# Second-build engine reordering: modulation broadcasts moved ahead of the sublayer-boundary chains, and both streams' chains tidied

A Trainium2 kernel in Tile, reviewed for correctness before it was run.

## The reference

~~~python
import math
import jax, jax.numpy as jnp
from jax import lax
import numpy as np
D_MODEL = 1024
BATCH = 1
SEQ = 256
DEPTH = 2
N_MIXERS = 2
N_LAYERS_A = (DEPTH + 1) // 2
N_LAYERS_B = DEPTH // 2
D_FF = 2752
FFN_HALF = 0.5
ROPE_THETA = 500000.0
ROT_FRAC = 4
Q_BLOCK = 128
EPS = 1e-6
N_MOD = 9
A_HEADS = 16
A_HEAD_DIM = 64
A_KV_DIM = 64
IDX_HEADS = 8
IDX_DIM = 64
TOPK_MAX = 256
A_Q = A_HEADS * A_HEAD_DIM
A_IN = A_Q + 2 * A_KV_DIM + IDX_HEADS * IDX_DIM + IDX_DIM + IDX_HEADS
B_HEADS = 8
B_HEAD_DIM = 64
B_V_DIM = 2 * B_HEAD_DIM
B_QK = 2 * B_HEADS * B_HEAD_DIM
B_IN = 2 * B_QK + B_HEADS * B_V_DIM
kernel_name = "hybrid_dsa_diffattn_macaron_adaln"
def rmsnorm(x, g):
    xf = x.astype(jnp.float32)
    y = xf * lax.rsqrt(jnp.mean(xf * xf, axis=-1, keepdims=True) + EPS)
    return (y * g.astype(jnp.float32)).astype(x.dtype)
def modulate(h, shift, scale):
    return h * (1.0 + scale[:, None, :]) + shift[:, None, :]
def swiglu(h, w_gate, w_up, w_down):
    return (jax.nn.silu(h @ w_gate) * (h @ w_up)) @ w_down
def rope_tables(positions, head_dim):
    rot = head_dim // ROT_FRAC
    inv = ROPE_THETA ** (-jnp.arange(0, rot, 2, dtype=jnp.float32) / rot)
    ang = positions.astype(jnp.float32)[..., None] * inv
    return jnp.cos(ang), jnp.sin(ang)
def apply_rope(x, cos, sin):
    half = cos.shape[-1]
    rot = 2 * half
    shp = cos.shape[:2] + (1,) * (x.ndim - 3) + (half,)
    cos = cos.reshape(shp)
    sin = sin.reshape(shp)
    x1 = x[..., :half].astype(jnp.float32)
    x2 = x[..., half:rot].astype(jnp.float32)
    xr = jnp.concatenate([x1 * cos - x2 * sin, x2 * cos + x1 * sin], axis=-1)
    return jnp.concatenate([xr.astype(x.dtype), x[..., rot:]], axis=-1)
def dsa_mixer(h, w_in, w_out, cos, sin):
    B, S, _ = h.shape
    top_k = min(TOPK_MAX, S // 4)
    proj = h @ w_in
    o1 = A_Q
    o2 = o1 + A_KV_DIM
    o3 = o2 + A_KV_DIM
    o4 = o3 + IDX_HEADS * IDX_DIM
    o5 = o4 + IDX_DIM
    q = apply_rope(proj[..., :o1].reshape(B, S, A_HEADS, A_HEAD_DIM), cos, sin)
    k = apply_rope(proj[..., o1:o2], cos, sin)
    v = proj[..., o2:o3]
    qi = apply_rope(proj[..., o3:o4].reshape(B, S, IDX_HEADS, IDX_DIM), cos, sin)
    ki = apply_rope(proj[..., o4:o5], cos, sin)
    wi = proj[..., o5:].astype(jnp.float32) * (IDX_HEADS ** -0.5 * IDX_DIM ** -0.5)
    ki32 = ki.astype(jnp.float32)
    key_pos = jnp.arange(S)
    scale = A_HEAD_DIM ** -0.5
    gather = jax.vmap(lambda arr, ids: arr[ids])
    def block(i):
        start = i * Q_BLOCK
        t = start + jnp.arange(Q_BLOCK)
        q_b = lax.dynamic_slice_in_dim(q, start, Q_BLOCK, axis=1)
        qi_b = lax.dynamic_slice_in_dim(qi, start, Q_BLOCK, axis=1)
        wi_b = lax.dynamic_slice_in_dim(wi, start, Q_BLOCK, axis=1)
        logits = jnp.einsum('bthd,bsd->bths', qi_b.astype(jnp.float32), ki32)
        score = jnp.einsum('bth,bths->bts', wi_b, jax.nn.relu(logits))
        causal = key_pos[None, :] <= t[:, None]
        score = jnp.where(causal[None], score, -jnp.inf)
        _, idx = lax.top_k(score, top_k)
        k_sel = gather(k, idx).astype(jnp.float32)
        v_sel = gather(v, idx).astype(jnp.float32)
        s = jnp.einsum('bthd,btkd->bhtk', q_b.astype(jnp.float32), k_sel) * scale
        valid = idx <= t[None, :, None]
        s = jnp.where(valid[:, None], s, -jnp.inf)
        p = jax.nn.softmax(s, axis=-1)
        o = jnp.einsum('bhtk,btkd->bthd', p, v_sel)
        return o.reshape(B, Q_BLOCK, A_HEADS * A_KV_DIM).astype(h.dtype)
    out = lax.map(block, jnp.arange(S // Q_BLOCK))
    out = jnp.transpose(out, (1, 0, 2, 3)).reshape(B, S, A_HEADS * A_KV_DIM)
    return out @ w_out
def diff_mixer(h, w_in, w_out, lam, subln_g, cos, sin, layer_idx):
    B, S, _ = h.shape
    lam_init = 0.8 - 0.6 * math.exp(-0.3 * layer_idx)
    proj = h @ w_in
    q = apply_rope(proj[..., :B_QK].reshape(B, S, 2, B_HEADS, B_HEAD_DIM), cos, sin)
    k = apply_rope(proj[..., B_QK:2 * B_QK].reshape(B, S, 2, B_HEADS, B_HEAD_DIM), cos, sin)
    v = proj[..., 2 * B_QK:].reshape(B, S, B_HEADS, B_V_DIM)
    lam32 = lam.astype(jnp.float32)
    lam_val = (jnp.exp(jnp.sum(lam32[0] * lam32[1])) - jnp.exp(jnp.sum(lam32[2] * lam32[3]))
               + lam_init)
    k32 = k.astype(jnp.float32)
    v32 = v.astype(jnp.float32)
    key_pos = jnp.arange(S)
    scale = B_HEAD_DIM ** -0.5
    def block(i):
        start = i * Q_BLOCK
        t = start + jnp.arange(Q_BLOCK)
        q_b = lax.dynamic_slice_in_dim(q, start, Q_BLOCK, axis=1).astype(jnp.float32)
        s = jnp.einsum('btchd,bschd->bchts', q_b, k32) * scale
        causal = key_pos[None, :] <= t[:, None]
        s = jnp.where(causal, s, -jnp.inf)
        p = jax.nn.softmax(s, axis=-1)
        a = p[:, 0] - lam_val * p[:, 1]
        o = jnp.einsum('bhts,bshe->bthe', a, v32)
        o = rmsnorm(o, subln_g) * (1.0 - lam_init)
        return o.reshape(B, Q_BLOCK, B_HEADS * B_V_DIM).astype(h.dtype)
    out = lax.map(block, jnp.arange(S // Q_BLOCK))
    out = jnp.transpose(out, (1, 0, 2, 3)).reshape(B, S, B_HEADS * B_V_DIM)
    return out @ w_out
def setup_inputs(seed: int = 0) -> dict:
    key = jax.random.key(seed)
    ks = jax.random.split(key, 18)
    f32 = jnp.float32
    def nrm(k, shape, fan_in, scale=1.0):
        return jax.random.normal(k, shape, f32) * (scale * fan_in ** -0.5)
    x = jax.random.normal(ks[0], (BATCH, SEQ, D_MODEL), f32)
    c = jax.random.normal(ks[1], (BATCH, D_MODEL), f32)
    offsets = jax.random.randint(ks[2], (BATCH, 1), 0, 1024, dtype=jnp.int32)
    positions = offsets + jnp.arange(SEQ, dtype=jnp.int32)[None, :]
    return {
        "x": x,
        "c": c,
        "positions": positions,
        "ada_w": nrm(ks[3], (DEPTH, D_MODEL, N_MOD * D_MODEL), D_MODEL, 0.5),
        "ada_b": 0.02 * jax.random.normal(ks[4], (DEPTH, N_MOD * D_MODEL), f32),
        "pre_norm": 1.0 + 0.05 * jax.random.normal(ks[5], (DEPTH, 3, D_MODEL), f32),
        "post_norm": 1.0 + 0.05 * jax.random.normal(ks[6], (DEPTH, 3, D_MODEL), f32),
        "ffn_w_gate": nrm(ks[7], (DEPTH, 2, D_MODEL, D_FF), D_MODEL),
        "ffn_w_up": nrm(ks[8], (DEPTH, 2, D_MODEL, D_FF), D_MODEL),
        "ffn_w_down": nrm(ks[9], (DEPTH, 2, D_FF, D_MODEL), D_FF),
        "dsa_w_in": nrm(ks[10], (N_LAYERS_A, D_MODEL, A_IN), D_MODEL),
        "dsa_w_out": nrm(ks[11], (N_LAYERS_A, A_HEADS * A_KV_DIM, D_MODEL), A_HEADS * A_KV_DIM),
        "diff_w_in": nrm(ks[12], (N_LAYERS_B, D_MODEL, B_IN), D_MODEL),
        "diff_w_out": nrm(ks[13], (N_LAYERS_B, B_HEADS * B_V_DIM, D_MODEL), B_HEADS * B_V_DIM),
        "diff_lambda": 0.1 * jax.random.normal(ks[14], (N_LAYERS_B, 4, B_HEAD_DIM), f32),
        "diff_subln": 1.0 + 0.05 * jax.random.normal(ks[15], (N_LAYERS_B, B_V_DIM), f32),
    }
def reference(x, c, positions, ada_w, ada_b, pre_norm, post_norm, ffn_w_gate, ffn_w_up,
              ffn_w_down, dsa_w_in, dsa_w_out, diff_w_in, diff_w_out, diff_lambda, diff_subln):
    cos, sin = rope_tables(positions, A_HEAD_DIM)
    cond = jax.nn.silu(c)
    for i in range(DEPTH):
        mod = cond @ ada_w[i] + ada_b[i]
        sh0, sc0, g0, sh1, sc1, g1, sh2, sc2, g2 = jnp.split(mod, N_MOD, axis=-1)
        h = modulate(rmsnorm(x, pre_norm[i, 0]), sh0, sc0)
        y = swiglu(h, ffn_w_gate[i, 0], ffn_w_up[i, 0], ffn_w_down[i, 0])
        x = x + FFN_HALF * g0[:, None, :] * rmsnorm(y, post_norm[i, 0])
        h = modulate(rmsnorm(x, pre_norm[i, 1]), sh1, sc1)
        j = i // N_MIXERS
        if i % N_MIXERS == 0:
            y = dsa_mixer(h, dsa_w_in[j], dsa_w_out[j], cos, sin)
        else:
            y = diff_mixer(h, diff_w_in[j], diff_w_out[j], diff_lambda[j], diff_subln[j],
                           cos, sin, i)
        x = x + g1[:, None, :] * rmsnorm(y, post_norm[i, 1])
        h = modulate(rmsnorm(x, pre_norm[i, 2]), sh2, sc2)
        y = swiglu(h, ffn_w_gate[i, 1], ffn_w_up[i, 1], ffn_w_down[i, 1])
        x = x + FFN_HALF * g2[:, None, :] * rmsnorm(y, post_norm[i, 2])
    return x
_drawn_inputs = setup_inputs
def setup_inputs(seed=0):
    import zlib
    import numpy as np
    out = dict(_drawn_inputs(seed))
    spreads = {}
    factors = {}
    for name, (base, spread) in spreads.items():
        noise = np.random.default_rng([zlib.crc32(name.encode()), seed]).standard_normal(out[name].shape)
        drawn = base * np.exp(spread * noise) if base else spread * noise
        out[name] = __import__('jax').numpy.asarray(drawn.astype(out[name].dtype))
    for name, factor in factors.items():
        out[name] = (out[name] * factor).astype(out[name].dtype)
    return out
~~~

## The kernel before

This version passed the check below.

Parts that the change does not touch are left out, as marked.

~~~python
import math
from contextlib import ExitStack
import concourse.bass as bass
import concourse.tile as tile
from concourse import mybir
from concourse._compat import with_exitstack
F32 = mybir.dt.float32
F32R = mybir.dt.float32r
I32 = mybir.dt.int32
AF = mybir.ActivationFunctionType
OP = mybir.AluOpType
AX = mybir.AxisListType
PSUM = bass.MemoryType.PSUM
D = 1024
DFF = 2752
EPS = 1e-6
EPS_COL = 0.032
INV_FREQ = [500000.0 ** (-i / 16.0) for i in range(0, 16, 2)]
NEG = -1e30
LAM_INIT = 0.8 - 0.6 * math.exp(-0.3 * 1)
HALF = 480
JOINT = [[960, 512], [1472, 512], [1984, 512], [2496, 256]]
LAG = 5
WBUFS = 7
RAWBUFS = 5
URGENT = 300
LAGX = 2
LAGN = 3
FDEL = [1, 3]
SETUP = [54, 60]
APRI = 0
TPRI = [200, 200]
BGSTART = [29, 2, 0, 0, 0, 4]
BGEND = [2, 2, 6, 5, 6, 0]
PEJ = [3, 2, 2, 3]
PIECES = [(i * 256, 256) for i in range(4)]
BIGBUFS = 11
MODBUFS = 5
EARLY = 3
BGCUM = [20, 24, 40, 55, 60, 64]
def bcast_rows(ap, n):
    return bass.AP(tensor=ap.tensor, offset=ap.offset, ap=[[0, 128], [1, n]])
@with_exitstack
def trunk(ctx, tc, x, c, positions, ada_w, ada_b, pre_norm, post_norm, ffn_w_gate, ffn_w_up,
          ffn_w_down, dsa_w_in, dsa_w_out, diff_w_in, diff_w_out, diff_lambda, diff_subln, out, draft=None):
    nc = tc.nc
    consts = ctx.enter_context(tc.tile_pool(name="consts", bufs=1))
    wpool = ctx.enter_context(tc.tile_pool(name="wpool", bufs=WBUFS))
    rawp = ctx.enter_context(tc.tile_pool(name="rawp", bufs=RAWBUFS))
    actp = ctx.enter_context(tc.tile_pool(name="actp", bufs=1))
    tmpp = ctx.enter_context(tc.tile_pool(name="tmpp", bufs=4))
    small = ctx.enter_context(tc.tile_pool(name="small", bufs=2))
    psum = ctx.enter_context(tc.tile_pool(name="psum", bufs=1, space=PSUM))
    def urgent():
        return tc.high_priority(offset=URGENT)
    def tmp(name, shape=(128, 1024), dt=F32):
        return tmpp.tile(list(shape), dt, name=name, tag="tmp")
    def big(name, shape, dt=F32):
        return actp.tile(list(shape), dt, name=name, tag="big", bufs=BIGBUFS)
    def acc_tile(name):
        return psum.tile([128, 2, 512], F32, name=name, tag="acc", bufs=2)
    def tr_tile(name):
        return psum.tile([128, 4, 128], F32, name=name, tag="tr", bufs=2)
    def s_tile(name):
        return psum.tile([128, 4, 128], F32, name=name, tag="sc", bufs=2)
    def half(hf):
        return slice(hf * 512, (hf + 1) * 512)
    def flat(t):
        return t.rearrange("p a b -> p (a b)")
    HT = consts.tile([128, 2, 2, 8, 128], F32R, name="HT")
    crow = consts.tile([128, 8], F32, name="crow")
    nc.sync.dma_start(crow, c.rearrange("o (p j) -> (o p) j", j=8))
    X = []
    for t in range(2):
        xt = consts.tile([128, D + 2], F32, name=f"x{t}")
        nc.vector.memset(xt[:, D:D + 2], EPS_COL)
        X.append(xt)
    epsc = consts.tile([128, 1], F32, name="epsc")
    nc.vector.memset(epsc, EPS)
    jp = tmp("jp", (128, 128), I32)
    nc.gpsimd.iota(jp, pattern=[[1, 128]], base=0, channel_multiplier=-1)
    ident = consts.tile([128, 128], F32, name="ident")
    nc.vector.tensor_scalar(ident, jp, 0.0, None, op0=OP.is_equal)
    negc = consts.tile([128, 256], F32, name="negc")
    nc.vector.memset(negc[:, 0:128], 0.0)
    nc.vector.tensor_scalar(negc[:, 128:256], jp, 0.0, -NEG, op0=OP.is_gt, op1=OP.mult)
    ones = consts.tile([128, 128], F32, name="ones")
    nc.vector.memset(ones, 1.0)
    onesr = consts.tile([128, 128], F32R, name="onesr")
    nc.vector.tensor_copy(onesr, ones)
    mhalf = consts.tile([128, 8], F32, name="mhalf")
    nc.vector.memset(mhalf, -0.5)
    scond = consts.tile([128, 8], F32, name="scond")
    nc.scalar.activation(scond, crow, AF.Silu)
    cos2 = consts.tile([128, 2, 16], F32, name="cos2")
    sin2 = consts.tile([128, 2, 16], F32, name="sin2")
    lamneg = consts.tile([128, 1], F32, name="lamneg")
    sublnc = consts.tile([128, 1], F32, name="sublnc")
    def setup_rope():
        pi = small.tile([128, 2], I32, name="pi", bufs=1)
        nc.sync.dma_start(pi, positions.rearrange("o (t p) -> p (o t)", p=128))
        pf = small.tile([128, 2], F32, name="pf", bufs=1)
        nc.vector.tensor_copy(pf, pi)
        invf = small.tile([128, 8], F32, name="invf", bufs=1)
        for i in range(8):
            nc.vector.memset(invf[:, i:i + 1], INV_FREQ[i])
        ang = small.tile([128, 2, 8], F32, name="ang", bufs=1)
        for t in range(2):
            nc.vector.tensor_scalar(ang[:, t, :], invf, pf[:, t:t + 1], None, op0=OP.mult)
        kk = small.tile([128, 2, 8], F32, name="kk", bufs=1)
        magic = 12582912.0
        nc.vector.tensor_scalar(kk, ang, 1.0 / (2 * math.pi), magic, op0=OP.mult, op1=OP.add)
        nc.vector.tensor_scalar(kk, kk, magic, None, op0=OP.subtract)
        c1 = 6.28125
        c2 = math.floor((2 * math.pi - c1) * 2 ** 19) / 2 ** 19
        c3 = 2 * math.pi - c1 - c2
        for cc in (c1, c2, c3):
            nc.vector.scalar_tensor_tensor(ang, kk, -cc, ang, op0=OP.mult, op1=OP.add)
        nc.vector.tensor_scalar(ang, ang, math.pi, -math.pi, op0=OP.min, op1=OP.max)
        an = small.tile([128, 2, 8], F32, name="an", bufs=1)
        nc.vector.tensor_scalar(an, ang, -1.0, None, op0=OP.mult)
        nc.vector.tensor_tensor(an, an, ang, op=OP.max)
        nc.vector.tensor_scalar(an, an, -1.0, math.pi / 2, op0=OP.mult, op1=OP.add)
        nc.scalar.activation(sin2[:, :, 8:16], ang, AF.Sin)
        nc.scalar.activation(cos2[:, :, 0:8], an, AF.Sin)
        nc.vector.tensor_copy(cos2[:, :, 8:16], cos2[:, :, 0:8])
        nc.vector.tensor_scalar(sin2[:, :, 0:8], sin2[:, :, 8:16], -1.0, None, op0=OP.mult)
    def setup_diff():
        lb = small.tile([128, 4, 64], F32, name="lb", bufs=1)
        nc.sync.dma_start(lb.rearrange("p a b -> p (a b)"), bcast_rows(diff_lambda, 256))
        pr = small.tile([128, 2, 64], F32, name="lpr", bufs=1)
        nc.vector.tensor_tensor(pr, lb[:, 0:4:2, :], lb[:, 1:4:2, :], op=OP.mult)
        sm = small.tile([128, 2], F32, name="lsm", bufs=1)
        nc.vector.tensor_reduce(sm, pr, AX.X, OP.add)
        nc.scalar.activation(sm, sm, AF.Exp)
        nc.vector.tensor_tensor(lamneg, sm[:, 1:2], sm[:, 0:1], op=OP.subtract)
        nc.vector.tensor_scalar(lamneg, lamneg, -LAM_INIT, None, op0=OP.add)
        nc.sync.dma_start(sublnc, diff_subln.rearrange("o d -> d o"))
        nc.vector.tensor_scalar(sublnc, sublnc, 1.0 - LAM_INIT, None, op0=OP.mult)
    blocks = []
    block_of = []
    def add_matrix(w, k_tot, c0, n, r0=0):
        for k0 in range(0, k_tot, 256):
            rows = min(256, k_tot - k0)
            for j in range((rows + 127) // 128):
                block_of.append((len(blocks), j))
            blocks.append((w, r0 + k0, rows, c0, n, False))
    def add_joint(w, c0, n):
        rows = 128 * 1024 // n
        for k0 in range(0, D, rows):
            block_of.append((len(blocks), 0))
            blocks.append((w, k0, rows, c0, n, True))
    def add_ffn(l, s):
        gate, up, down = ffn_w_gate[l, s], ffn_w_up[l, s], ffn_w_down[l, s]
        if (l, s) == (0, 0):
            for k0 in range(0, D, 256):
                b = len(blocks)
                block_of.extend([(b, 0), (b + 1, 0), (b, 1), (b + 1, 1)])
                blocks.append((gate, k0, 256, 0, 2 * HALF, False))
                blocks.append((up, k0, 256, 0, HALF, False))
            add_matrix(up, D, HALF, HALF)
        else:
            add_matrix(gate, D, 0, 2 * HALF)
            add_matrix(up, D, 0, 2 * HALF)
        for c0, n in JOINT:
            add_joint(gate, c0, n)
            add_joint(up, c0, n)
        add_matrix(down, 2 * HALF, 0, D)
        add_matrix(down, DFF - 2 * HALF, 0, D, r0=2 * HALF)
    OPENS = {}
    def opens():
        for i in range((EARLY + 1) // 2):
            OPENS[len(blocks) + i] = i
    add_ffn(0, 0)
    opens()
    add_matrix(dsa_w_in[0], D, 1024, 712)
    add_matrix(dsa_w_in[0], D, 0, 1024)
    add_matrix(dsa_w_out[0], D, 0, 1024)
    opens()
    add_ffn(0, 1)
    opens()
    add_ffn(1, 0)
    opens()
    add_matrix(diff_w_in[0], D, 1024, 1024)
    add_matrix(diff_w_in[0], D, 0, 1024)
    add_matrix(diff_w_in[0], D, 2048, 1024)
    add_matrix(diff_w_out[0], D, 0, 1024)
    opens()
    add_ffn(1, 1)
    W = {}
    MARK = {"free": set(), "early": set(), "chain": {}, "out": {}}
    def free(ins):
        MARK["free"].add(ins.ins.name)
    def early(ins):
        MARK["early"].add(ins.ins.name)
    def link(t, n, part, ins):
        if 0 < n < 6:
            MARK["chain"].setdefault((t, n), []).append((str(ins.ins.engine), part, ins.ins.name))
    def halves_of(raw, hl):
        free(nc.scalar.copy(hl[0], raw))
        free(nc.vector.tensor_tensor(hl[1], raw, hl[0].bitcast(F32), op=OP.subtract))
    def make_block(b):
        w, k0, rows, c0, n, joint = blocks[b]
        src = w[k0:k0 + rows, c0:c0 + n]
        if joint:
            raw = rawp.tile([128, rows // 128, n], F32, name="raw", tag="raw")
            nc.sync.dma_start(raw, src.rearrange("(j p) n -> p j n", p=128))
            hl = wpool.tile([128, 2, rows // 128, n], F32R, name="wj", tag="whl")
            halves_of(raw, (hl[:, 0], hl[:, 1]))
            return [(hl[:, 0], hl[:, 1])]
        raw = rawp.tile([128, 2, 1024], F32, name="raw", tag="raw")
        full = rows // 128
        rest = rows - full * 128
        nc.sync.dma_start(raw[:, 0:full, 0:n], src[0:full * 128].rearrange("(j p) n -> p j n", p=128))
        if rest:
            for p in (0, 64):
                nc.sync.dma_start(raw[p:p + 64, full, 0:n], src[full * 128:rows])
        made = []
        for j in range(full + (1 if rest else 0)):
            r = 128 if j < full else rest
            if draft and b in OPENS and 2 * OPENS[b] + j < EARLY:
                hi, lo = (big(name, (128, 1024), F32R) for name in ("whi", "wlo"))
                mark = early
            else:
                hl = wpool.tile([128, 2, 1024], F32R, name="whl", tag="whl")
                hi, lo = hl[:, 0], hl[:, 1]
                mark = free
            mark(nc.scalar.copy(hi[:, 0:n], raw[:, j, 0:n]))
            mark(nc.vector.tensor_tensor(lo[0:r, 0:n], raw[0:r, j, 0:n], hi[0:r, 0:n].bitcast(F32), op=OP.subtract))
            made.append((hi, lo))
        return made
    def weight(i):
        b, j = block_of[i]
        if b not in W:
            W[b] = make_block(b)
        return W[b][j]
    pos = [0, 0]
    def mm(t, acc, a_hl, k, halves, first, last, rows=128):
        w = weight(pos[t])
        pos[t] += 1
# ... lines 241 to 243 left out
        if rows == 128:
            steps = ((hi, 0, 128), (hi, 1, 128), (lo, 0, 128))
        else:
            steps = ((a_hl[:, 0, k, :], 0, 128), (hi, 1, rows))
        for lhs, part, r in steps:
            c0 = 0
            for hf, n in enumerate(halves):
                seq.append((hf, lhs, w[part][0:r, c0:c0 + n], n))
                c0 += n
        if last:
            seq.sort(key=lambda m: m[0])
        seen = set()
        for i, (hf, lhs, rhs, n) in enumerate(seq):
            ins = nc.tensor.matmul(acc[:, hf, 0:n], lhs, rhs, start=(first and hf not in seen),
                                   stop=(last and i % 3 == 2))
            seen.add(hf)
        return ins
    def mm_joint(acc, k0, n, first, last):
        w = weight(pos[0])
        pos[0] += 1
# ... lines 264 to 267 left out
        for j in range(kt):
            for b in range(nb):
                for i, (wp, hp) in enumerate(((0, 0), (0, 1), (1, 0))):
                    nc.tensor.matmul(a[:, b, :], w[wp][:, j, b * 128:(b + 1) * 128], HT[:, :, hp, k0 + j, :],
                                     start=(first and j == 0 and i == 0 and b % 2 == 0),
                                     stop=(last and j == kt - 1 and i == 2), skip_group_check=True)
    MOD = {}
    def mod_tile(n, name):
        MOD.setdefault(n, {})[name] = t = consts.tile([128, D], F32, name=name, tag="mod", bufs=MODBUFS)
        return t
    def ada_items(n, part):
        l, s = divmod(n, 3)
        c0 = (3 * s + part) * D
        box = {}
        def begin():
            box["a"] = a = mod_tile(n, ("sh", "g", "pg")[part])
            nc.gpsimd.memset(a, 0.0)
            nc.sync.dma_start(a[0:1, :], ada_b[l:l + 1, c0:c0 + 1024])
        def go(i):
            raw = rawp.tile([128, 2, 1024], F32, name="araw", tag="raw")
            nc.sync.dma_start(raw, ada_w[l, :, c0:c0 + 1024].rearrange("(p j) n -> p j n", j=8)[:, 2 * i:2 * i + 2, :])
            a = box["a"]
            with tc.high_priority(offset=APRI):
                for j in range(2):
                    free(nc.vector.scalar_tensor_tensor(a, raw[:, j, :], scond[:, 2 * i + j:2 * i + j + 1], a,
                                                        op0=OP.mult, op1=OP.add))
        def end():
            a = box["a"]
            hl = rawp.tile([128, 2, 1024], F32R, name="ahl", tag="raw")
            if part:
                pb = tmp("pnb")
                nc.sync.dma_start(pb, bcast_rows((post_norm if part == 2 else pre_norm)[l, s], D))
            nc.scalar.copy(hl[:, 0, :], a)
            nc.vector.tensor_tensor(hl[:, 1, :], a, hl[:, 0, :].bitcast(F32), op=OP.subtract)
            m = a
            for hf in range(2):
                sl = half(hf)
                ps = tr_tile("ps_m")
                nc.tensor.matmul(flat(ps), onesr, hl[:, 0, sl], start=True, stop=False)
                nc.tensor.matmul(flat(ps), onesr, hl[:, 1, sl], start=False, stop=True)
                if part == 0:
                    nc.scalar.copy(m[:, sl], flat(ps))
                elif part == 1:
                    nc.vector.scalar_tensor_tensor(m[:, sl], flat(ps), 1.0, pb[:, sl], op0=OP.add, op1=OP.mult)
                else:
                    nc.vector.scalar_tensor_tensor(m[:, sl], flat(ps), 1.0 if s == 1 else 0.5, pb[:, sl],
                                                   op0=OP.mult, op1=OP.mult)
        def item(i):
            if i == 0:
                begin()
            go(i)
            if i == 3:
                end()
        return [lambda i=i: item(i) for i in range(4)]
    def first_part(q):
        f0, n = PIECES[q]
        c = slice(f0, f0 + n)
        m = MOD[0]
        if q == 0:
            m["rows"] = big("abrow", (4, 2, 256))
            nc.sync.dma_start(m["rows"], ada_b[0:1, 0:2048].rearrange("o (a q n) -> (o q) a n", a=2, n=256))
            mod_tile(0, "g")
            mod_tile(0, "sh")
            m["pn"] = big("pnb0", (128, 1024))
        raws = []
        for i in range(4):
            raw = big("fraw", (128, 2, 2, n))
            src = ada_w[0, :, 0:2048].rearrange("(p j) (a n) -> p j a n", j=8, a=2)
            for part in range(2):
                nc.sync.dma_start(raw[:, :, part, :], src[:, 2 * i:2 * i + 2, part, c])
            raws.append(raw)
        if f0 % 512 == 0:
            nc.sync.dma_start(m["pn"][:, f0:f0 + 512], bcast_rows(pre_norm[0, 0, f0:f0 + 512], 512))
        pn = m["pn"][:, c]
        a = tmp("facc", (128, 2, n))
        ps = flat(tr_tile("ps_mod0"))[:, 0:2 * n]
        r = f0 // 256
        nc.tensor.matmul(ps, ident[0:4, r:r + 1].to_broadcast([4, 128]),
                         m["rows"][:, :, f0 % 256:f0 % 256 + n], start=True, stop=False)
        for j in range(8):
            rj = raws[j // 2][:, j % 2]
# ... lines 349 to 351 left out
            elif j >= 8 - PEJ[q]:
                nc.tensor.matmul(ps, sj.to_broadcast([128, 128]), flat(rj), start=False, stop=False)
            else:
                nc.vector.scalar_tensor_tensor(a, rj, sj, a, op0=OP.mult, op1=OP.add)
        nc.tensor.matmul(ps, ones, flat(a), start=False, stop=True)
        nc.vector.scalar_tensor_tensor(m["g"][:, c], ps[:, n:2 * n], 1.0, pn, op0=OP.add, op1=OP.mult)
        nc.scalar.copy(m["sh"][:, c], ps[:, 0:n])
    def rstd_of(ss, n, name):
        r = small.tile([128, 8], F32, name=name, tag="rstd", bufs=4)
        nc.vector.tensor_scalar(r[:, 0:n], ss, EPS, None, op0=OP.add)
        nc.gpsimd.tensor_tensor(r[:, 0:n], r[:, 0:n], mhalf[:, 0:n], op=OP.pow)
        return r
    def split(dst, part, src, rows=128):
        return (nc.scalar.copy(dst[0:rows, 0, part, :], src),
                nc.vector.tensor_tensor(dst[0:rows, 1, part, :], src, dst[0:rows, 0, part, :].bitcast(F32),
                                        op=OP.subtract))
    def normed(t, n=0):
        xt = X[t]
        ss = small.tile([128, 2], F32, name="ss", tag="ss", bufs=4)
        r = small.tile([128, 1], F32, name="rstd", tag="rstd1", bufs=4)
        for hf, w in enumerate((512, 513)):
            junk = tmp("junk", (128, 513))
            link(t, n, "b", nc.scalar.activation(junk[:, 0:w], xt[:, hf * 512:hf * 512 + w], AF.Square,
# ... lines 375 to 378 left out
    def modulated(n, t, r, hT, k0, m):
        c = slice(k0 * 128, (k0 + m) * 128)
        h = tmp("h", (128, m * 128))
        link(t, n, "h", nc.vector.tensor_tensor(h, X[t][:, c], MOD[n]["g"][:, c], op=OP.mult))
        link(t, n, "r", nc.vector.scalar_tensor_tensor(h, h, r, MOD[n]["sh"][:, c], op0=OP.mult, op1=OP.add))
        ps = tr_tile("ps_x")
        for j in range(m):
            link(t, n, "t", nc.tensor.transpose(ps[:, j, :], h[:, j * 128:(j + 1) * 128], ident))
        for ins in split(hT, slice(k0, k0 + m), ps[:, 0:m, :]):
            link(t, n, "c", ins)
    FIRST = {}
    def first_h(t, k):
        for q, (f0, n) in enumerate(PIECES):
            if f0 == k * 128 and q not in FIRST:
                FIRST[q] = True
                first_part(q)
                if q == 0:
                    FIRST["x"] = []
                    for u in range(2):
                        nc.sync.dma_start(X[u][:, 0:D], x[0, u * 128:(u + 1) * 128, :])
                        FIRST["x"].append(normed(u))
                for u in range(2):
                    modulated(0, u, *FIRST["x"][u], k, n // 128)
# ... lines 402 to 407 left out
    def transposed(hT, src, q, scale=None):
        ps = tr_tile("ps_a")
        for j in range(4):
            k = 4 * q + j
            nc.tensor.transpose(ps[:, j, :], src[:, k * 128:(k + 1) * 128], ident)
        if scale is None:
            split(hT, slice(4 * q, 4 * q + 4), ps)
        else:
            c = slice(4 * q, 4 * q + 4)
            nc.scalar.activation(hT[:, 0, c, :], ps, AF.Copy, scale=scale)
            nc.vector.scalar_tensor_tensor(hT[:, 1, c, :], ps, scale, hT[:, 0, c, :].bitcast(F32),
                                           op0=OP.mult, op1=OP.subtract)
    def postnorm(t, y, n, last=False):
        ss = small.tile([128, 2], F32, name="ssy", tag="ssy", bufs=4)
        r = small.tile([128, 1], F32, name="rstdy", tag="rstd1", bufs=4)
# ... lines 423 to 434 left out
        for hf in range(2):
            h = half(hf)
            link(t, n + 1, "x", nc.vector.scalar_tensor_tensor(X[t][:, h], u[:, h], r, X[t][:, h],
                                                               op0=OP.mult, op1=OP.add))
            if last:
                nc.sync.dma_start(out[0, t * 128:(t + 1) * 128, h], X[t][:, h])
    def matmuls(t, acc, a_hl, halves, k_tiles=8):
        for k in range(k_tiles):
            yield
            ins = mm(t, acc, a_hl, k, halves, k == 0, k == k_tiles - 1)
        return ins
    JOINED = {}
    def ffn(t, n):
        acts = []
        def gated(act_f, w):
# ... lines 450 to 453 left out
            for j in range(nb):
                nc.tensor.transpose(ps[:, j, :], act_f[:, j * 128:j * 128 + 128], ident)
            nc.scalar.copy(aT[:, 0, 0:nb, :], ps[:, 0:nb, :])
            nc.vector.tensor_tensor(aT[:, 1, 0:full, :], ps[:, 0:full, :], aT[:, 0, 0:full, :].bitcast(F32),
                                    op=OP.subtract)
# ... lines 459 to 461 left out
            for j in range(nb):
                acts.append((aT[:, :, j:j + 1, :], min(128, w - j * 128)))
        if n:
            with urgent():
# ... lines 466 to 474 left out
            nc.vector.tensor_tensor(act, up[:, :, 0:HALF], sg, op=OP.mult)
        else:
            ga = acc_tile("gate")
            ua = s_tile("upA").rearrange("p (o a) b -> p o (a b)", o=1)
# ... lines 479 to 496 left out
        if t == 0:
            while n not in JOINED:
                yield "wait"
            acts.extend((a[:, :, :, 0:128], 128) for a in JOINED[n])
        else:
            both = []
            for c0, w in JOINT:
# ... lines 504 to 521 left out
        y = acc_tile("ydown")
        for k, (a, rows) in enumerate(acts):
            yield
            ins = mm(t, y, a, 0, (512, 512), k == 0, k == len(acts) - 1, rows=rows)
# ... lines 526 to 538 left out
    SH = {}
    def blocks_T(src, n, dst=None, hl=None):
        for q in range(0, n, 4):
            m = min(4, n - q)
# ... lines 543 to 568 left out
    def dsa(t, n):
        with urgent():
# ... lines 571 to 574 left out
            if t == 0:
                SH["kk"] = small.tile([128, 2, 128], F32, name="kk32", bufs=1)
                SH["kkhl"] = big("kkhl", (128, 2, 2, 256), F32R)
                SH["v"] = small.tile([128, 2, 64], F32, name="vdsa", bufs=1)
# ... lines 579 to 581 left out
        with urgent():
            A = tmp("pA", (128, 712))
# ... lines 584 to 590 left out
            wi = small.tile([128, 8], F32, name="wi")
# ... lines 592 to 620 left out
            def logits(gi):
                S = flat(s_tile("dsaL"))
# ... lines 623 to 633 left out
        with tc.high_priority(offset=TPRI[t]):
            m8 = small.tile([128, 8], F32, name="m8")
# ... lines 636 to 644 left out
        with urgent():
# ... lines 646 to 653 left out
            O = acc_tile("dsaO")
            sums = small.tile([128, 16], F32, name="sums")
            mn = small.tile([128, 16], F32, name="mn")
# ... lines 657 to 666 left out
            def soft(u):
                PP = big("PP", (128, 2, 512))
                P = PP[:, 0].rearrange("p (a b) -> p a b", b=256)
# ... lines 670 to 673 left out
            def turn(u):
# ... lines 675 to 678 left out
                PT = pb[u][1]
                nc.scalar.copy(PT[:, 0:2 * nb, :], ps[:, 0:2 * nb, :])
                ptb[u] = PT
            def values(u):
                for i, h in enumerate(heads_of(u)):
                    for b in range(nb):
                        nc.tensor.matmul(flat(O)[:, h * 64:(h + 1) * 64], ptb[u][:, i * nb + b, :], v[:, b, :],
                                         start=(b == 0), stop=(b == nb - 1), skip_group_check=True)
            rs = small.tile([128, 16], F32, name="rsd")
            o = tmp("o")
            oT = HT[:, t]
            def finish(u):
# ... lines 691 to 700 left out
                transposed(oT, o, hf)
            pipelined(8, [scores, soft, turn, values] + [None] * FDEL[0] + [finish])
        y = acc_tile("ydsa")
        ins = yield from matmuls(t, y, oT, (512, 512))
        MARK["out"][t, n] = ins.ins.name
        with urgent():
            postnorm(t, y, n)
    def diff(t, n):
# ... lines 709 to 719 left out
        with urgent():
            k = tmp("ksb")
            for hf in range(2):
                nc.scalar.copy(k[:, half(hf)], ka[:, hf, :])
            rope(k.rearrange("p (g d) -> p g d", d=64), 16, t)
            blocks_T(k, 8, dst=(lambda i, m: kq[0][:, i:i + m, :]) if t == 0 else None,
                     hl=lambda p, i, m: khl[p][i // 4][:, 0:m, keys])
        qa = acc_tile("projQd")
        yield from matmuls(t, qa, hT, (512, 512))
        with urgent():
# ... lines 730 to 733 left out
            if t == 0:
                blocks_T(q, 8, dst=lambda i, m: kq[1][:, i:i + m, :])
            else:
                qT = [big("diffq", (128, 2, 4, 128), F32R) for _ in range(2)]
                blocks_T(q, 8, hl=lambda p, i, m: qT[i // 4][:, p, 0:m, :])
            def qk(out, cc, h):
                p = slice(64 * (h % 2), 64 * (h % 2) + 64)
                b = h // 2
                if t == 0:
                    product(out, kq[1][p, 4 * cc + b, :], kq[0][p, 4 * cc + b, :])
                else:
                    product(out, (qT[cc][p, 0, b, :], qT[cc][p, 1, b, :]), (khl[0][cc][p, b, :], khl[1][cc][p, b, :]))
            mn = small.tile([128, 16], F32, name="mn")
            sums = small.tile([128, 16], F32, name="sums")
            rs = small.tile([128, 16], F32, name="rsd")
            ss = small.tile([128, 8], F32, name="sso")
            per = 256 // nk
            order = []
            for g in range(0, 8, 2 * per):
                for par in range(2):
                    order += [g + par + 2 * j for j in range(per)]
            sb, pb, ptb = {}, {}, {}
            def scores(u):
                if u % per == 0:
                    sb[u // per] = flat(s_tile("diffS"))
                    for j in range(per):
                        for cc in range(2):
                            a = (2 * j + cc) * nk
                            qk(sb[u // per][:, a:a + nk], cc, order[u + j])
            def soft(u):
                h = order[u]
                P = big("Pd", (128, 2, 256))
                S = sb[u // per]
                j = u % per
                softmax(P, nk, [S[:, (2 * j + cc) * nk:(2 * j + cc + 1) * nk] for cc in range(2)],
                        negc[:, 256 - nk:256], mn, sums, 2 * h)
                pb[u] = P
            def blend(u):
                h = order[u]
                P = pb[u]
                f = rs[:, h:h + 1]
                nc.vector.reciprocal(f, sums[:, 2 * h + 1:2 * h + 2])
                nc.vector.tensor_scalar(f, f, sums[:, 2 * h:2 * h + 1], lamneg, op0=OP.mult, op1=OP.mult)
                nc.vector.scalar_tensor_tensor(P[:, 0, 0:nk], P[:, 1, 0:nk], f, P[:, 0, 0:nk],
                                               op0=OP.mult, op1=OP.add)
            together = 4 // nb
            PT = [big("PTd", (128, 8, 128)) for _ in range(nb)]
            tb = {}
            def turn(u):
# ... lines 783 to 785 left out
                for b in range(nb):
                    nc.tensor.transpose(tb[0][:, p0 + b, :], pb[u][:, 0, b * 128:(b + 1) * 128], ident)
                if u % together == together - 1:
                    a = nb * (u + 1) - 4
                    nc.scalar.copy(PT[a // 8][:, a % 8:a % 8 + 4, :], tb[0])
            pipelined(8, [scores, soft, blend, turn])
        va = acc_tile("projV")
        yield from matmuls(t, va, hT, (512, 512))
        with urgent():
            SH["v", t] = big("diffv", (128, 1024))
            for hf in range(2):
                nc.scalar.copy(SH["v", t][:, half(hf)], va[:, hf, :])
            O = acc_tile("diffO")
            Of = flat(O)
            def values(u):
                h = order[u]
                for b in range(nb):
                    a = nb * u + b
                    nc.tensor.matmul(Of[:, h * 128:(h + 1) * 128], PT[a // 8][:, a % 8, :],
                                     SH["v", b][:, h * 128:(h + 1) * 128], start=(b == 0), stop=(b == nb - 1),
                                     skip_group_check=True)
            o = tmp("od")
            oT = HT[:, t]
            def finish(u):
# ... lines 810 to 813 left out
                e = small.tile([128, 4], F32, name="epss")
                nc.vector.scalar_tensor_tensor(e, s1, EPS, s1, op0=OP.mult, op1=OP.mult)
                for h in range(4 * hf, 4 * hf + 4):
                    jk = tmp("jk", (128, 128))
                    nc.scalar.activation(jk, Of[:, h * 128:(h + 1) * 128], AF.Square, scale=128 ** -0.5,
                                         accum_out=ss[:, h:h + 1])
                nc.vector.tensor_tensor(e, e, ss[:, 4 * hf:4 * hf + 4], op=OP.add)
                nc.gpsimd.tensor_tensor(e, e, mhalf[:, 0:4], op=OP.pow)
                nc.vector.tensor_tensor(o[:, half(hf)].rearrange("p (h d) -> p h d", d=128),
                                        O[:, hf, :].rearrange("p (h d) -> p h d", d=128),
                                        e[:, :, None].to_broadcast([128, 4, 128]), op=OP.mult)
                transposed(oT, o, hf, scale=sublnc[:, 0:1])
            pipelined(8, [values] + [None] * FDEL[1] + [finish])
        y = acc_tile("ydiff")
        ins = yield from matmuls(t, y, oT, (512, 512))
        MARK["out"][t, n] = ins.ins.name
        with urgent():
            postnorm(t, y, n)
    SUB = [ffn, dsa, ffn, ffn, diff, ffn]
    FSTEP = 16 + 2 * sum(8 * w // 1024 for _, w in JOINT) + (2 * HALF + 127) // 128 + (DFF - 2 * HALF) // 128
    NSTEP = [FSTEP + 8, 24, FSTEP, FSTEP, 32, FSTEP]
    ENDS = [sum(NSTEP[:n + 1]) for n in range(6)]
    bg = []
    made = [0]
    CUM = [0] + BGCUM
# ... lines 839 to 841 left out
    def background():
        p = max(pos)
        n = min(i for i in range(6) if p <= ENDS[i])
        i = p - (ENDS[n] - NSTEP[n])
        while later and p >= later[0][0]:
            later.pop(0)[1]()
        i0 = BGSTART[n]
        part = min(1.0, max(0.0, (i - i0) / (NSTEP[n] - BGEND[n] - i0)))
        want = CUM[n] + math.ceil(part * (CUM[n + 1] - CUM[n]))
        while made[0] < want:
            bg[made[0]]()
# ... lines 853 to 860 left out
    gens = [stream(0), stream(1)]
    alive = [True, True]
    def lag():
        left = min(e - pos[0] for e in ENDS if e >= pos[0])
        return LAG + (LAGX if left < LAGN else 0)
    waits = False
    while alive[0] or alive[1]:
        t = 0 if alive[0] and not waits and (pos[0] - pos[1] < lag() or not alive[1]) else 1
        waits = False
        if alive[t]:
            try:
                waits = next(gens[t]) == "wait"
            except StopIteration:
                alive[t] = False
        background()
    names = [i.name for i in nc.cur_bb.bb.instructions]
    if draft:
        keep_order(tc, arranged({e: [names[i] for i in places] for e, places in draft.items()}, MARK))
    return names
def engine_orders(nc, names):
    place = {name: i for i, name in enumerate(names)}
    orders = {}
    for block in nc.main_func.blocks:
        for i in block.instructions:
            if i.name in place:
                orders.setdefault(str(i.engine), []).append(place[i.name])
    return orders
def keep_order(tc, orders):
    traced = {i.name: i for i in tc.nc.cur_bb.bb.instructions}
    for names in orders.values():
        for a, b in zip(names, names[1:]):
            tc.add_manual_dep(traced[b], a, mybir.DependencyInfo(mybir.DependencyClass.NoSync,
                                                                 mybir.DependencyReason.DATA), reason="order")
ROOM = {"a": 1, "b": 2, "x": 1, "r": 1}
def arranged(orders, mark):
    for n in range(1, 6):
        chain = mark["chain"][0, n]
        free = mark["free"] | {name for _, _, name in mark["chain"][1, n]}
        for order in (orders["EngineType.Activation"], orders["EngineType.DVE"]):
            part = {name: p for _, p, name in chain}
            at = [i for i, name in enumerate(order) if name in part]
            left = {p: sum(part.get(name) == p for name in order) for p in set(part.values())}
            new, held, room = [], [], 0
            behind = at[-1] + 1
            ahead = [name for name in order[at[0]:behind + 12] if name in mark["early"]]
            for name in ahead:
                order.remove(name)
            order[at[0]:at[0]] = ahead
            at = [i for i, name in enumerate(order) if name in part]
            for name in order[at[0]:at[-1] + 1]:
                if name in free:
                    held.append(name)
                else:
                    new.append(name)
                    p = part.get(name)
                    if p:
                        left[p] -= 1
                        room = 0 if left[p] else ROOM.get(p, 0)
                new += held[:room]
                room, held = room - len(held[:room]), held[room:]
            order[at[0]:at[-1] + 1] = new + held
        order = orders["EngineType.PE"]
        turns = [name for _, p, name in chain if p == "t"]
        for name in turns:
            order.remove(name)
        last = order.index(mark["out"][1, n - 1])
        order[last - 4:last] = turns[:4] + order[last - 4:last] + turns[4:]
    return orders
_INS = ['x', 'c', 'positions', 'ada_w', 'ada_b', 'pre_norm', 'post_norm', 'ffn_w_gate', 'ffn_w_up',
        'ffn_w_down', 'dsa_w_in', 'dsa_w_out', 'diff_w_in', 'diff_w_out', 'diff_lambda', 'diff_subln']
def kernel(**inputs):
    import numpy as _np
    import concourse.bacc as _bacc
    from concourse.bass_utils import run_bass_kernel_spmd as _run
    def build(draft=None):
        nc = _bacc.Bacc("TRN2", target_bir_lowering=False, num_devices=1)
        args = []
        for name in _INS:
            a = arrays[f"in_{name}_dram"]
            args.append(nc.dram_tensor(f"in_{name}_dram", a.shape, mybir.dt.from_np(a.dtype),
                                       kind="ExternalInput").ap())
        args.append(nc.dram_tensor("out_0_dram", (1, 256, 1024), F32, kind="ExternalOutput").ap())
        with tile.TileContext(nc) as tc:
            names = trunk(tc, *args, draft=draft)
        return nc, names
    arrays = {f"in_{name}_dram": _np.ascontiguousarray(inputs[name]) for name in _INS}
    nc, _ = build(draft=engine_orders(*build()))
    r = _run(nc, [arrays], core_ids=[0])
    return r.results[0]["out_0_dram"]
~~~

## The change

The kernel is built twice. The first build's per-engine instruction orders are rearranged and imposed on the second build with no-sync dependencies. The change tags the adaLN broadcast matmuls and their PSUM evacuations as "spread" and pulls any that fall inside the boundary between two sublayers in front of stream 0's norm chain. The interleaving of weight splits is now also tightened around stream 1's chain. The boundary into sublayer 1 is left as the scheduler made it, and its early weight tiles are dropped.

~~~diff
--- before.py
+++ after.py
@@ -171,9 +171,8 @@
     def opens():
         for i in range((EARLY + 1) // 2):
             OPENS[len(blocks) + i] = i
     add_ffn(0, 0)
-    opens()
     add_matrix(dsa_w_in[0], D, 1024, 712)
     add_matrix(dsa_w_in[0], D, 0, 1024)
     add_matrix(dsa_w_out[0], D, 0, 1024)
     opens()
@@ -187,13 +186,15 @@
     add_matrix(diff_w_out[0], D, 0, 1024)
     opens()
     add_ffn(1, 1)
     W = {}
-    MARK = {"free": set(), "early": set(), "chain": {}, "out": {}}
+    MARK = {"free": set(), "early": set(), "spread": set(), "chain": {}, "out": {}}
     def free(ins):
         MARK["free"].add(ins.ins.name)
     def early(ins):
         MARK["early"].add(ins.ins.name)
+    def spread(ins):
+        MARK["spread"].add(ins.ins.name)
     def link(t, n, part, ins):
         if 0 < n < 6:
             MARK["chain"].setdefault((t, n), []).append((str(ins.ins.engine), part, ins.ins.name))
     def halves_of(raw, hl):
@@ -302,17 +303,18 @@
             m = a
             for hf in range(2):
                 sl = half(hf)
                 ps = tr_tile("ps_m")
-                nc.tensor.matmul(flat(ps), onesr, hl[:, 0, sl], start=True, stop=False)
-                nc.tensor.matmul(flat(ps), onesr, hl[:, 1, sl], start=False, stop=True)
+                spread(nc.tensor.matmul(flat(ps), onesr, hl[:, 0, sl], start=True, stop=False))
+                spread(nc.tensor.matmul(flat(ps), onesr, hl[:, 1, sl], start=False, stop=True))
                 if part == 0:
-                    nc.scalar.copy(m[:, sl], flat(ps))
+                    ins = nc.scalar.copy(m[:, sl], flat(ps))
                 elif part == 1:
-                    nc.vector.scalar_tensor_tensor(m[:, sl], flat(ps), 1.0, pb[:, sl], op0=OP.add, op1=OP.mult)
+                    ins = nc.vector.scalar_tensor_tensor(m[:, sl], flat(ps), 1.0, pb[:, sl], op0=OP.add, op1=OP.mult)
                 else:
-                    nc.vector.scalar_tensor_tensor(m[:, sl], flat(ps), 1.0 if s == 1 else 0.5, pb[:, sl],
-                                                   op0=OP.mult, op1=OP.mult)
+                    ins = nc.vector.scalar_tensor_tensor(m[:, sl], flat(ps), 1.0 if s == 1 else 0.5, pb[:, sl],
+                                                         op0=OP.mult, op1=OP.mult)
+                spread(ins)
         def item(i):
             if i == 0:
                 begin()
             go(i)
@@ -891,41 +893,48 @@
         for a, b in zip(names, names[1:]):
             tc.add_manual_dep(traced[b], a, mybir.DependencyInfo(mybir.DependencyClass.NoSync,
                                                                  mybir.DependencyReason.DATA), reason="order")
 ROOM = {"a": 1, "b": 2, "x": 1, "r": 1}
+def tidied(order, chain, free):
+    part = {name: p for _, p, name in chain}
+    at = [i for i, name in enumerate(order) if name in part]
+    left = {p: sum(part.get(name) == p for name in order) for p in set(part.values())}
+    new, held, room = [], [], 0
+    for name in order[at[0]:at[-1] + 1]:
+        if name in free:
+            held.append(name)
+        else:
+            new.append(name)
+            p = part.get(name)
+            if p:
+                left[p] -= 1
+                room = 0 if left[p] else ROOM.get(p, 0)
+        new += held[:room]
+        room, held = room - len(held[:room]), held[room:]
+    return order[:at[0]] + new + held + order[at[-1] + 1:]
 def arranged(orders, mark):
-    for n in range(1, 6):
-        chain = mark["chain"][0, n]
-        free = mark["free"] | {name for _, _, name in mark["chain"][1, n]}
-        for order in (orders["EngineType.Activation"], orders["EngineType.DVE"]):
-            part = {name: p for _, p, name in chain}
-            at = [i for i, name in enumerate(order) if name in part]
-            left = {p: sum(part.get(name) == p for name in order) for p in set(part.values())}
-            new, held, room = [], [], 0
-            behind = at[-1] + 1
-            ahead = [name for name in order[at[0]:behind + 12] if name in mark["early"]]
-            for name in ahead:
-                order.remove(name)
+    for n in range(2, 6):
+        chains = [mark["chain"][t, n] for t in range(2)]
+        own = [{name for _, _, name in chain} for chain in chains]
+        for e in ("EngineType.Activation", "EngineType.DVE"):
+            order = orders[e]
+            at = [i for i, name in enumerate(order) if name in own[0]]
+            end = max(i for i, name in enumerate(order) if name in own[1])
+            ahead = [name for i, name in enumerate(order[at[0]:end])
+                     if name in mark["spread"] or name in mark["early"] and i < at[-1] + 13 - at[0]]
+            order = [name for name in order if name not in set(ahead)]
             order[at[0]:at[0]] = ahead
-            at = [i for i, name in enumerate(order) if name in part]
-            for name in order[at[0]:at[-1] + 1]:
-                if name in free:
-                    held.append(name)
-                else:
-                    new.append(name)
-                    p = part.get(name)
-                    if p:
-                        left[p] -= 1
-                        room = 0 if left[p] else ROOM.get(p, 0)
-                new += held[:room]
-                room, held = room - len(held[:room]), held[room:]
-            order[at[0]:at[-1] + 1] = new + held
+            order = tidied(order, chains[0], mark["free"] | own[1])
+            orders[e] = tidied(order, chains[1], mark["free"])
         order = orders["EngineType.PE"]
-        turns = [name for _, p, name in chain if p == "t"]
-        for name in turns:
+        turns = [name for _, p, name in chains[0] if p == "t"]
+        others = [name for _, p, name in chains[1] if p == "t"]
+        spread = [name for name in order[order.index(turns[0]):order.index(others[-1])] if name in mark["spread"]]
+        for name in turns + spread:
             order.remove(name)
         last = order.index(mark["out"][1, n - 1])
         order[last - 4:last] = turns[:4] + order[last - 4:last] + turns[4:]
+        order[last - 24:last - 24] = spread
     return orders
 _INS = ['x', 'c', 'positions', 'ada_w', 'ada_b', 'pre_norm', 'post_norm', 'ffn_w_gate', 'ffn_w_up',
         'ffn_w_down', 'dsa_w_in', 'dsa_w_out', 'diff_w_in', 'diff_w_out', 'diff_lambda', 'diff_subln']
 def kernel(**inputs):
~~~

## The check

The check is the build for the chip, then a run in the instruction-level simulator with its race detector on. The run must end, and the outputs must be finite and agree with the reference within bounds. The ways it can end:

A. it passes
B. a data race: two accesses to the same memory (SBUF, PSUM or DRAM) that nothing orders, a PSUM bank conflict among them
C. a semaphore race: a wait that different increments can meet, or an increment or clear that is not ordered with a wait and can change what the wait sees
D. deadlock or hang: instructions wait on each other for ever, whether the build finds the cycle, the simulator stops, or the run times out
E. NaN or inf turns up in an output or on the way
F. wrong values: finite, but they differ from the reference by more than the check allows
G. a read of memory that was never written or still holds another tile's data, or an access out of bounds
H. the build refuses the kernel: no space, an operand or instruction that the hardware rules do not allow, or a check of the builder such as low-precision accumulation
I. the chip stops the program with an error

## The review, before the run

**What the edit can change.** The arithmetic, shapes and operands are the same as before. The first build is identical, since `OPENS` matters only `if draft`. Apart from the three k-tiles of sub 1 that go back to `whl` tiles, only the lists given to `keep_order` differ, so the main risk is a cycle between an imposed order and a data or slot dependency.

**Least trusted: the `tr` PSUM tag.** `ps_m` (broadcast) and `ps_x` (chain transposes) share tag "tr" with `bufs=2`. Tiles of one tag are first written in code order, so it matters where the code traces them.

- `FSTEP` = 16+28+8+14 = 66, so `NSTEP` = [74,24,66,66,32,66]. Each ada part has 4 items, and the fourth runs `end()`.
- Sub 3 makes items 40..54 (`BGCUM` 55). Item 55 has 55 % 4 = 3, so it is an `end()`, provided the elided lines append parts whole.
- In sub 4, `want = 55 + ceil(5*i/26)`, so item 55 is made at i=1.
- When `pos[0]` reaches e = ENDS[3], stream 0 traces its postnorm and its n=4 chain before its next yield. At p=e the count is still 55.
- The lag is 7 there. Stream 1 takes one step, stream 0 reaches e+1, and item 55 is traced. Stream 1 reaches e only at `pos[0]`=e+4.

The code order of "tr" first writes at n=4 is therefore two `ps_x` (stream 0), two `ps_m` (item 55), two `ps_x` (stream 1).

In the first build these matmuls fall between `turns[0]` and `others[-1]`, which is exactly the slice that `spread` collects. The new order puts the first four turns at `last - 4` and `spread` at `last - 24`, so `ps_m` must be written before stream 0's `ps_x`. The slot order demands the opposite.

ACT and DVE give a second cycle. `ahead` puts the `ps_m` evacuation before stream 0's splits. Both slots go first to `ps_x`, and a slot returns only after `split` has read it. That split is queued behind an evacuation that waits for a `ps_m` slot.

The old code moved turns only past stream 1's output matmuls, with no "tr" write between, so it never inverted the tag.

**Other boundaries.** Last `end()` before each: item 23 at i=18 of 24, item 39 at 57 of 66, item 59 at 21 of 32. First `end()` after: i=12, 13, 51. None is traced between the two chains, so n=2, 3, 5 should yield no PE spread.

**Evacuation ahead of its producer.** `hl` copies are unmarked and do not move. If one lay after `at[0]`, its evacuation would overtake it and close a cycle. For item 55 the raw tiles prefetch several steps ahead, so `hl` is probably finished by about e-4. This is likely safe but not enforced.

**Tidying stream 1's chain.** Free weight splits are held until the last "c", apart from the `ROOM` allowances (at most a few per engine). Stream 0 is running by then and needs splits near e+4..e+6. If one of its matmuls precedes `others[-1]` on PE while its split is held behind "c", that is another cycle. This is borderline and cannot be closed from the visible lines.

**Checked and sound.**
- List surgery: removed names all sit at or after `at[0]`, so the insertion index holds; `orders[e]` is reassigned.
- "early" tiles use tag "big", with no other "big" first write visibly crossed.
- Paired spread matmuls keep start-then-accumulate order when all four move.
- Races: data semaphores are still generated; the manual edges only add order.
- PSUM: one 512-column fp32 bank per `ps_m`; accumulation flags unchanged.
- Removing `opens()` for sub 1 returns three k-tiles to the ordinary `whl` tiles.
- No new uninitialised read, dtype or numeric change.

The expected failure is a second build that cannot schedule the `tr` tiles at n=4.

A 0.31, B 0.01, C 0.01, D 0.62, E 0.01, F 0.01, G 0.01, H 0.02, I 0.00

Forecast: D.

## The result

The version deadlocked.

~~~text
DeadlockException: Deadlock detected!
  line 956, in kernel: nc, _ = build(draft=engine_orders(*build()))
  line 952, in build: with tile.TileContext(nc) as tc:
~~~

## The repair

A later version passed the same check. Against the failing version:

~~~diff
--- before.py
+++ after.py
@@ -913,33 +913,33 @@
     return order[:at[0]] + new + held + order[at[-1] + 1:]
 def arranged(orders, mark):
     for n in range(2, 6):
         chains = [mark["chain"][t, n] for t in range(2)]
         own = [{name for _, _, name in chain} for chain in chains]
         for e in ("EngineType.Activation", "EngineType.DVE"):
             order = orders[e]
             at = [i for i, name in enumerate(order) if name in own[0]]
             end = max(i for i, name in enumerate(order) if name in own[1])
-            ahead = [name for i, name in enumerate(order[at[0]:end])
-                     if name in mark["spread"] or name in mark["early"] and i < at[-1] + 13 - at[0]]
-            order = [name for name in order if name not in set(ahead)]
+            ahead = [name for name in order[at[0]:at[-1] + 13] if name in mark["early"]]
+            behind = [name for name in order[at[0]:end] if name in mark["spread"]]
+            order = [name for name in order if name not in set(ahead + behind)]
             order[at[0]:at[0]] = ahead
             order = tidied(order, chains[0], mark["free"] | own[1])
-            orders[e] = tidied(order, chains[1], mark["free"])
+            order = tidied(order, chains[1], mark["free"])
+            place = max(order.index(name) for _, p, name in chains[1] if p in "bx" and name in order) + 1
+            order[place:place] = behind
+            orders[e] = order
         order = orders["EngineType.PE"]
         turns = [name for _, p, name in chains[0] if p == "t"]
-        others = [name for _, p, name in chains[1] if p == "t"]
-        spread = [name for name in order[order.index(turns[0]):order.index(others[-1])] if name in mark["spread"]]
-        for name in turns + spread:
+        for name in turns:
             order.remove(name)
         last = order.index(mark["out"][1, n - 1])
         order[last - 4:last] = turns[:4] + order[last - 4:last] + turns[4:]
-        order[last - 24:last - 24] = spread
     return orders
 _INS = ['x', 'c', 'positions', 'ada_w', 'ada_b', 'pre_norm', 'post_norm', 'ffn_w_gate', 'ffn_w_up',
         'ffn_w_down', 'dsa_w_in', 'dsa_w_out', 'diff_w_in', 'diff_w_out', 'diff_lambda', 'diff_subln']
 def kernel(**inputs):
     import numpy as _np
     import concourse.bacc as _bacc
     from concourse.bass_utils import run_bass_kernel_spmd as _run
     def build(draft=None):
         nc = _bacc.Bacc("TRN2", target_bir_lowering=False, num_devices=1)
~~~

## Which parts matter

Each of these was run through the same check:

- only the part of the repair at lines 936 to 936 (from `order[last - 24:last - 24] = spread`) of the failing version: deadlocked, as before

## Why

**Which build failed.** The traceback ends in `build`, at the exit of `with tile.TileContext(nc) as tc:`, where scheduling happens. Both calls to `build` stand on the named line. The draft build traces the same instructions as in the passing version, because `OPENS` acts only `if draft`, so the second build, with the imposed orders, is the one that fails.

**The lines at fault.** On ACT and DVE, `ahead` takes every `mark["spread"]` evacuation between stream 0's first chain instruction and stream 1's last. `order[at[0]:at[0]] = ahead` then puts them before stream 0's first chain instruction on that engine.

**The order of events at n=4.** With whole parts appended to `bg`, item 55 is an `end()`. It is made when `max(pos)` is 231, one past `ENDS[3]` = 230. Stream 0 reaches 230 and traces its chain first. Stream 1 reaches 230 only when stream 0 is at 234. The first writes of tag "tr" (`bufs=2`) therefore stand in the code as two `ps_x` of stream 0, two `ps_m`, then two `ps_x` of stream 1.

The holder, stream 0's `ps_x`, comes before the waiter, `ps_m`. Tiles of one tag are first written in code order, so the broadcast matmul must follow stream 0's transposes. Those need the `h` that DVE computes, and through `r` the `Square` that ACT computes. The imposed order puts the evacuation before that work, on DVE or on ACT, whichever holds it. The evacuation waits for its matmul, the matmul for the transposes, and the transposes for work listed behind the evacuation. That is a cycle.

In the draft, the same tag order puts the evacuations after stream 0's first chain instruction. Stream 1's `ps_x` can get a slot only from an earlier release. So at least one evacuation must lie in the slice.

PE repeats the inversion: `order[last - 24:last - 24] = spread` puts the `ps_m` matmuls ahead of `turns`. Dropping that line alone still deadlocked. The matmuls collected in `spread` were then in no PE list at all, since `turns + spread` had been removed, so the scheduler could place them late. The PE insertion is thus not needed for the deadlock, which fits the ACT/DVE cycle. Whether it would deadlock by itself was not run.

**The repair.** `behind` takes the evacuations out of `ahead` and inserts them after stream 1's last "b" or "x" on that engine. They no longer stand before stream 0's chain, and the wait can end. The PE list keeps the `ps_m` matmuls at their draft places, which respect the tag order. This cures the contradiction and does not merely quiet the checker. The new place still comes from the draft and not from the tag order, so it is no guarantee for another layout.

**What is not enough for it.** The repaired version keeps `tidied` on both chains, the loop from 2, and the dropped `opens()`. Its "early" filter takes the span of the kernel before the change, which the failing version also cut off at `end`. None of the parts that the repaired version keeps is enough for the fault.

**What stays open.** The message names no instruction and no n. A second account also fits. The copies that fill `hl` in `end()` carry no mark. If they lay after `at[0]` in the draft, the evacuation was moved ahead of its own producers. The repair removes that cycle too. The background list is built in lines left out, so item 55's part, and with it the engine that evacuates, is not settled.

## On a chip

Nothing would reach the chip, because the build stops. If such orders were emitted, ScalarE and VectorE queues are strict FIFO (the Trainium skill, "PSUM — Partial Sum Buffer"), so an evacuation placed ahead of work that its own matmul needs would hang them. In the slot account, however, part of the cycle is the builder's rule on first writes of a tag; no run shown says whether silicon would hang under a different slot assignment.

## The review in hindsight

The review was right. The deciding step was to place the "tr" tiles in code order from `NSTEP`, `BGCUM` and the lag: "two `ps_x` (stream 0), two `ps_m` (item 55), two `ps_x` (stream 1)".

It gave the PE inversion first and ACT/DVE as "a second cycle". The run without the PE insertion still deadlocked, so the PE inversion is not needed for the result, which fits the second cycle. That cycle was argued through `split` releasing a slot. A shorter proof was at hand: stream 0's transposes need `h` and `r` on DVE and, through `r`, the `Square` on ACT; on whichever engine evacuates, that work already stands behind the evacuation, and the tag's first-write order closes the loop without counting free slots.

"Tidying stream 1's chain" was left open as a possible cycle. The repaired version keeps that tidying and passes. The unmarked `hl` copies were called "likely safe but not enforced"; no run shown has settled that.

## What to carry to other kernels

When a change imposes engine orders on a traced program, list the first writes of each shared tag in code order and check that no imposed list asks for a later tile's first write, or anything that waits for it, before an earlier tile's first write or the work that write needs. Follow the wait through the engines: moving only a consumer ahead can close the cycle even when its producer is left free, as the run without the PE insertion indicates. When an instruction is moved forward, check that everything it reads moves with it or already stands before its new place.
